# Transformer layer with sparse top-k attention, latent attention, gating and norms

A Trainium2 kernel in raw Bass, and a series of changes to it. Each change is traced through the code, then its result is given.

The kernel is hand-scheduled: `schedule()` builds one list, `ORDER`, and Act, Pool, DVE and PE each walk it and run their own part of every stage. SP loads 41 weight blocks into three raw slots; Act writes the high part and Pool or DVE the low part into a small ring, and PE multiplies in three passes. Projection jobs use `ps_j`, and Act and DVE empty it. Scores go to `ps_s`, transposed probabilities through `ps_t` into `pt`, and the value products into `ps_o`. Counting semaphores such as `job_mm`, `job_act`, `job_dve`, `t_mm` and `t_act` order the engines.

## The inputs

The reference program's inputs, by name, type and shape:

~~~text
x: float32 [1, 512, 1024]
meta_tokens: float32 [16, 1024]
ln_emb_g: float32 [1024]
ln_emb_b: float32 [1024]
w_in: float32 [1, 1024, 3560]
w_uq: float32 [1, 256, 768]
q_norm_g: float32 [1, 256]
w_ukv: float32 [1, 128, 1024]
kv_norm_g: float32 [1, 128]
rel_bias: float32 [32, 8]
w_out: float32 [1, 1024, 1024]
ln_post_g: float32 [1, 1024]
ln_post_b: float32 [1, 1024]
~~~

## The kernel

This version passes the check below. Parts that the changes do not touch are left out, as marked.

~~~python
import math
from contextlib import ExitStack
import concourse.bass as bass
import concourse.mybir as mybir
import numpy as np
F32 = mybir.dt.float32
F32R = mybir.dt.float32r
BF16 = mybir.dt.bfloat16
ALU = mybir.AluOpType
ACT = mybir.ActivationFunctionType
AX_X = mybir.AxisListType.X
P = 128
D = 1024
DC = D // P
META = 16
NQ = 512
T = META + NQ
QT = NQ // P
TILES = [(4, META), (0, P), (1, P), (2, P), (3, P)]
CUT = (512, 512, 512, 320)
HIGH_BY_DVE = (2, 4, 6)
HEADS = 8
HD = 64
PAIRS = HEADS // 2
ROPE = 32
QL = 256
KVL = 128
TOPK = 128
PICKED = TOPK - META
ROUNDS = PICKED // 8
BUCKETS = 32
ALPHA = 2.0 ** 0.25
LN_EPS = 1e-5
RMS_EPS = 1e-6
SCALE_A = HD ** -0.5
SCALE_B = (HD + ROPE) ** -0.5
SCALE_W = HEADS ** -0.5
MASKED = -float(2.0 ** 100)
FUTURE = -1e38
TAKEN = -3.4e38
QA, KA, VA, GA, QI, KI, WI, CQ, CKV, KPE, GB = 0, 512, 1024, 1536, 2048, 2560, 2624, 2632, 2888, 3016, 3048
CHUNKS = [(128 * j, min(128, T - 128 * j)) for j in range(5)]
NK = [META + 128 * (i + 1) for i in range(QT)]
POFF = [0, 144, 416, 816]
PW = 1344
SOFF = [800, 0, 1024, 272]
UNITS = [[3, 1, 0], [2]]
CO = [0, 512, 912, 1184, 1328]
IOFF = [896, 1024, 512, 0]
IW = 1280
VECW = 656
RING = 4
RAW = 3
BLOCKS = ([("cq", 0), ("cq", 1), ("ckv", 0), ("kpe", 0), ("ki", 0)] + [("qi", p) for p in range(PAIRS)]
          + [("gate", c) for c in range(DC)] + [("uqpe", 0), ("uv", 0), ("uqk", 1)])
BLOCKS += [("va", 0), ("va", 1), ("va", 2), ("va", 3), ("uqk", 3)]
for _p in range(PAIRS):
    BLOCKS += [("qa", _p), ("ka", _p)]
BLOCKS += [("out", g) for g in range(8)]
WIDE = {("cq", 0), ("ckv", 0), ("va", 0), ("va", 2)}
EXTRA = [("out", 4), ("out", 5)]
NB = {b: n for n, b in enumerate(BLOCKS)}
UP = [(("uv", 0), 4), (("uqk", 1), 0), (("uqk", 1), 3), (("uqk", 3), 0)]
SLOT, PREV = [], []
_pos, _owner = 0, {}
for _b in BLOCKS:
    if _b in WIDE and _pos % 2:
        _pos += 1
    if _b in EXTRA:
        SLOT.append(RING + EXTRA.index(_b))
        PREV.append(None)
        continue
    SLOT.append(_pos % RING)
    PREV.append(_owner.get(_pos % RING))
    _owner[_pos % RING] = len(SLOT) - 1
    _pos += 1
LOW_BY_DVE = [b in (("out", 0), ("out", 2), ("out", 4)) for b in BLOCKS]
def last_reader(b):
    kind, n = BLOCKS[b]
    return {"cq": ("cq", 0, 4), "ckv": ("ckv", 0, 4), "kpe": ("ckv", 0, 4), "ki": ("ki", 0, 1),
            "uqpe": ("qpe", 1, 1), "uv": ("kn", 0, 1), "uqk": ("kn", 2 if n == 1 else 3, 1), "va": ("va", n // 2, 4),
            "ka": ("ka", n, 1), "out": ("out", n, 3)}.get(kind, (kind, n, 0))
def schedule():
    order, loaded = [], [0]
    def need(block, extra=0):
        while loaded[0] < len(BLOCKS) and (loaded[0] <= NB[block] or extra):
            prev = PREV[loaded[0]]
            if (prev is not None and ("J",) + last_reader(prev) not in order
                    or BLOCKS[loaded[0]] in EXTRA and ("S", 2 * HEADS - 1) not in order):
                assert loaded[0] > NB[block], (block, BLOCKS[prev])
                break
            extra -= loaded[0] > NB[block]
            order.append(("W", loaded[0]))
            loaded[0] += 1
    def job(kind, n=0, m=0, extra=1):
        block = {"cq": ("cq", 1), "ckv": ("kpe", 0), "ki": ("ki", 0), "qpe": ("uqpe", 0), "uv": ("uv", 0),
                 "qn": UP[n % PAIRS][0], "kn": UP[n % PAIRS][0], "va": ("va", 2 * n + 1)}.get(kind, (kind, n))
        need(block)
        order.append(("J", kind, n, m))
        need(block, extra)
    for t in range(5):
        job("cq", 0, t)
    for t in range(5):
        job("ckv", 0, t)
        if t in (1, 4):
            order.append(("RES", t // 4))
    order.append(("RMS",))
    job("ki", 0, 0)
    job("ki", 0, 1)
    job("qi", 0)
    order.append(("RES", 2))
    job("qi", 1)
    order.append(("RES", 3))
    order.append(("LOW", 0))
    job("gate", 0)
    order.append(("LOW", 1))
    rounds = list(range(ROUNDS))
    for h in range(HEADS):
        order.append(("I", h))
        if h in (2, 4):
            job("gate", h // 2)
        if h in (1, 3):
            job("qi", h // 2 + 2)
    for c in range(3, DC):
        job("gate", c)
        order.append(("TOPK", rounds.pop(0)))
        if c in (3, 5):
            order.append(("TOPK", rounds.pop(0)))
    for g in range(2):
        job("qpe", g, 0)
        job("qpe", g, 1)
    order.append(("TOPK", rounds.pop(0)))
    for t in range(5):
        job("uv", 0, t)
    order.append(("ZERO",))
    job("qn", 0)
    job("kn", 0, 0)
    job("kn", 0, 1)
    va = [(g, t) for g in range(2) for t in range(5)]
    outs = [(g, t) for g in range(4) for t in range(QT)]
    for g in range(2 * HEADS):
        p = (g % HEADS) // 2
        more = p + 1 < PAIRS
        if g < HEADS:
            jobs = [("va", *va.pop(0)) for _ in range((2, 1, 1, 1, 2, 1, 2, 0)[g])]
            if g % 2 and more:
                jobs = [("qn", p + 1)] + jobs + [("kn", p + 1, 0), ("kn", p + 1, 1)]
            if g == HEADS - 1:
                jobs = [("qa", 0), ("ka", 0, 0), ("ka", 0, 1)]
        elif more:
            jobs = [("ka", p + 1, 0), ("ka", p + 1, 1)] if g % 2 else [("qa", p + 1)]
        else:
            jobs = [("out", *outs.pop(0)) for _ in range(6)]
        order += [("S", g), ("X", g)]
        values = [("PV", g - 2)] if g >= 2 else []
        if g < HEADS - 1:
            order += [("R", g)]
            if g == 0:
                order.append(("TOPK", rounds.pop(0)))
            if jobs[0][0] == "qn":
                job(*jobs.pop(0), extra=0)
            order += values
            between = jobs[-2:] if g % 2 and more else jobs[-1:]
            jobs = jobs[:-len(between)]
        elif not more:
            order += values
            job(*jobs.pop(0), extra=0)
            order += [("R", g)]
        else:
            order += [("R", g)]
        if g == HEADS - 1:
            order.append(("BIAS",))
        if g >= HEADS - 1:
            between = [] if more else [jobs.pop(), ]
        for j in jobs:
            job(*j, extra=int(j[0] == "out"))
        if g:
            order.append(("TP", g - 1))
        if HEADS - 1 <= g and more:
            order += values
        for j in between:
            job(*j, extra=int(j[0] == "out"))
        if g:
            order.append(("TQ", g - 1))
        need(BLOCKS[0], 2)
        if g < HEADS and rounds:
            order.append(("TOPK", rounds.pop(0)))
        if g == HEADS - 3:
            assert not rounds
            order.append(("MASK",))
        if g == 2 * HEADS - 3:
            order += [("MIX", c) for c in (4, 5, 6, 7)]
        if g == 2 * HEADS - 2:
            order += [("MIX", 0), ("MIX", 1)]
    order += [("TP", 2 * HEADS - 1), ("PV", 2 * HEADS - 2), ("TQ", 2 * HEADS - 1), ("MIX", 2)]
    while outs:
        job("out", *outs.pop(0))
    order.append(("PV", 2 * HEADS - 1))
    need(("out", 5))
    order += [("EARLY", 0), ("EARLY", 1), ("MIX", 3)]
    for t in range(QT):
        job("out", 4, t)
        job("out", 5, t)
        order.append(("LNA", t))
        if t:
            order.append(("LNC", t - 1))
        job("out", 6, t)
        job("out", 7, t)
        order.append(("LNB", t))
    order.append(("LNC", QT - 1))
    return order
ORDER = schedule()
JOBS = [s[1:] for s in ORDER if s[0] == "J"]
NJ = {j: n for n, j in enumerate(JOBS)}
EMPTY = {"cq": (1, 0), "ckv": (1, 0), "ki": (2, 2), "qi": (2, 2), "gate": (1, 0), "qpe": (0, 1), "uv": (1, 0),
         "qn": (1, 1), "kn": (1, 1), "va": (1, 0), "qa": (2, 2), "ka": (4, 4), "out": (0, 1)}
BY_ACT, BY_DVE = [0], [0]
for _j in JOBS:
    BY_ACT.append(BY_ACT[-1] + EMPTY[_j[0]][0])
    BY_DVE.append(BY_DVE[-1] + EMPTY[_j[0]][1])
BLOCK_OF = {"cq": lambda n, m: [("cq", 0), ("cq", 1)], "ckv": lambda n, m: [("ckv", 0), ("kpe", 0)],
            "ki": lambda n, m: [("ki", 0)], "qpe": lambda n, m: [("uqpe", 0)], "uv": lambda n, m: [("uv", 0)],
            "qn": lambda n, m: [UP[n][0]], "kn": lambda n, m: [UP[n][0]],
            "va": lambda n, m: [("va", 2 * n), ("va", 2 * n + 1)]}
MIXED = [s[1] for s in ORDER if s[0] == "MIX"]
LAST_JOB = [NJ[last_reader(_b)] for _b in range(len(BLOCKS))]
LAST_IN_JOB = max(n for n, j in enumerate(JOBS) if j[0] != "out")
TOPK_OPS = 2 * QT
def build(nc, x, meta, ln_emb_g, ln_emb_b, rel_bias, ln_post_g, ln_post_b, weights, gains, onehot, cos_t,
          sin_t, out):
    bias_dram = nc.dram_tensor("bias_by_distance", (HEADS, P, VECW), F32, kind="Internal").ap()
    ctx = ExitStack()
    with ctx:
        def sb(name, shape, dt=F32, into=None):
            return (into or ctx).enter_context(nc.sbuf_tensor(name, shape, dt))
        def sem(name):
            return ctx.enter_context(nc.semaphore(name))
# ... lines 238 to 300 left out
        ps_s = ctx.enter_context(nc.psum_tensor("ps_s", [P, 1536], F32))
        ps_t = ctx.enter_context(nc.psum_tensor("ps_t", [P, 1024], F32))
        ps_o = ctx.enter_context(nc.psum_tensor("ps_o", [P, 512], F32))
        ps_j = ctx.enter_context(nc.psum_tensor("ps_j", [P, 2, 512], F32))
# ... lines 305 to 368 left out
        def hbank(c):
            return (ps_s[:, 512:1024], ps_o[:, :], ps_t[:, 512:1024], ps_j[:, 1, :])[c % 4]
        def lbank(k):
            return (ps_s if k % 2 == 0 else ps_t)[:, 0:T]
        def cells(buf, b):
            kind = BLOCKS[b][0]
            rows = {"uv": 7, "uqk": 6 if BLOCKS[b][1] == 1 else 3}.get(kind, DC)
            cols = {"kpe": 72, "ki": HD}.get(kind, P)
            return buf[:, 0:rows, 0:cols]
        def raw_of(b):
            return cells(raw[:, b % RAW, :, :], b)
        def ring_of(high, b):
            buf, slot = (wh if high else wl), SLOT[b]
            if slot >= RING:
                buf, slot = (wxh if high else wxl), slot - RING
            return cells(buf[:, :, slot * P:slot * P + P], b)
        def low_made(eng, b):
            eng.wait_ge(w_low, LOW_BY_DVE[:b + 1].count(False))
            if any(LOW_BY_DVE[:b + 1]):
                eng.wait_ge(w_low_dve, LOW_BY_DVE[:b + 1].count(True))
        def slot_free(eng, b):
            if PREV[b] is not None:
                eng.wait_ge(job_mm, LAST_JOB[PREV[b]] + 1)
            if SLOT[b] >= RING:
                eng.wait_ge(s_neg, 4 * HEADS)
        def low_part(eng, b, done):
            eng.wait_ge(w_high, b + 1)
            slot_free(eng, b)
            eng.tensor_tensor(ring_of(False, b), raw_of(b), ring_of(True, b).bitcast(F32),
                              ALU.subtract).then_inc(done, 1)
        def high_part(act, b):
            act.wait_ge(raw_in[b % RAW], 16 * (b // RAW + 1))
            slot_free(act, b)
            act.activation(ring_of(True, b), raw_of(b), ACT.Copy).then_inc(w_high, 1)
        def q_free(act, kind, n):
            if kind == "qi" and n >= 2:
                act.wait_ge(i_mm, 3 * (2 * n - 2))
            if kind == "qa":
                act.wait_ge(i_mm, 3 * HEADS)
                if n >= 2:
                    act.wait_ge(s_mm, 2 * (HEADS + 2 * n - 2))
        def k_free(act, n):
            if n:
                act.wait_ge(s_mm, 2 * (HEADS + 2 * n))
            else:
                act.wait_ge(s_mm, 2 * HEADS)
                act.wait_ge(job_mm, NJ["kn", PAIRS - 1, 1] + 1)
                act.wait_ge(rope_t, 2)
                act.wait_ge(low_dve, 5)
                act.wait_ge(qpe_in, 32 * PAIRS)
        block = ctx.enter_context(nc.Block())
        @block.sync
        def _(sp):
# ... lines 422 to 427 left out
            for b in range(len(BLOCKS)):
                if b >= RAW:
                    low_made(sp, b - RAW)
                sp.dma_start(raw_of(b), cells(weights[b], b)).then_inc(raw_in[b % RAW], 16)
                if b == 3:
                    sp.dma_start(cos_sb[:, :], cos_t).then_inc(tab_in, 16)
                    sp.dma_start(sin_sb[:, :], sin_t).then_inc(tab_in, 16)
                if b == 5:
                    sp.wait_ge(vec_cp, 2)
                    sp.dma_start(bias_dram, vec_sb.unsqueeze(1).broadcast_to((HEADS, P, VECW))).then_inc(vec_out, 16)
                if b == 4:
                    sp.wait_ge(x_t, DC + 1)
                    sp.dma_start(emb_g, ln_emb_g.partition_broadcast(P)).then_inc(emb_in, 16)
                    sp.dma_start(emb_b, ln_emb_b.partition_broadcast(P)).then_inc(emb_in, 16)
            sp.wait_ge(t_mm, 6 * HEADS)
            sp.dma_start(post_g, ln_post_g[0].partition_broadcast(P)).then_inc(post_in, 16)
            sp.dma_start(post_b, ln_post_b[0].partition_broadcast(P)).then_inc(post_in, 16)
            for t in range(QT):
                for s, done in ((slice(CUT[t], D), y_done), (slice(0, CUT[t]), y_pool)):
                    sp.wait_ge(done, t + 1)
# ... lines 448 to 450 left out
        def _(pool):
# ... lines 452 to 465 left out
            for stage, *arg in ORDER:
                if stage == "W":
                    if not LOW_BY_DVE[arg[0]]:
                        low_part(pool, arg[0], w_low)
                elif stage == "RES":
# ... lines 471 to 497 left out
        def _(act):
            def spread_bias(h):
                src = bass.AP(bias_dram.tensor, h * P * VECW, [[VECW - 1, P], [1, T]])
                act.dma_start(bias[:, h, :], src).then_inc(bias_in[h], 16)
            for n in range(6):
                if n < 5:
# ... lines 504 to 530 left out
            for stage, *arg in ORDER:
# ... lines 532 to 534 left out
                elif stage == "J":
# ... lines 536 to 540 left out
                    if kind == "cq":
                        r = CHUNKS[m][1]
                        act.activation(low[0:r, m, 0:QL], bank[0:r, 0:QL], ACT.Copy).then_inc(job_act, 1)
                    elif kind == "ckv":
                        r = CHUNKS[m][1]
                        act.activation(low[0:r, m, QL:QL + 200], bank[0:r, 0:200], ACT.Copy).then_inc(job_act, 1)
                    elif kind == "ki":
                        for v in range(2):
                            act.activation(ki[HD * v:HD * v + HD, v, 264 * m:264 * m + 264], bank[0:HD, 0:264],
                                           ACT.Copy).then_inc(job_act, 1)
                    elif kind in ("qi", "qa"):
                        q_free(act, kind, n)
                        for e in range(2):
                            act.activation(qs[0:HD, n % 2, e, :], bank[HD * e:HD * e + HD, :], ACT.Copy,
                                           scale=SCALE_A).then_inc(job_act, 1)
                    elif kind == "gate":
                        if n == 0:
                            act.wait_ge(vec_out, 16)
                        act.activation(mix[:, n, :], bank, ACT.Silu).then_inc(job_act, 1)
                    elif kind == "uv":
                        r = CHUNKS[m][1]
                        act.activation(v_b[0:r, m, :], bank[0:r, :], ACT.Copy).then_inc(job_act, 1)
                    elif kind == "qn":
                        act.wait_ge(rope_t, n // 2 + 1)
                        if n:
                            act.wait_ge(s_mm, 4 * n)
                        for e in range(2):
                            r = 32 * ((2 * n + e) % 4)
                            act.dma_start(q_b[HD:HD + 32, e, :], qpe[r:r + 32, n // 2, :]).then_inc(qpe_in, 16)
                        act.activation(q_b[0:HD, 0, :], bank[0:HD, :], ACT.Copy).then_inc(job_act, 1)
                    elif kind == "kn":
                        if n:
                            act.wait_ge(s_mm, 4 * n)
                        act.activation(k_b[0:HD, 0, 264 * m:264 * m + 264], bank[0:HD, 0:264],
                                       ACT.Copy).then_inc(job_act, 1)
                    elif kind == "va":
                        r = CHUNKS[m][1]
# ... lines 578 to 580 left out
                        act.activation(v_a[0:r, m, 256 * n:256 * n + 256], bank[0:r, 0:256],
                                       ACT.Copy).then_inc(job_act, 1)
                    elif kind == "ka":
                        k_free(act, n)
                        for e in range(2):
                            for v in range(2):
                                act.activation(ks[HD * v:HD * v + HD, e, v, 264 * m:264 * m + 264],
                                               bank[HD * e:HD * e + HD, 0:264], ACT.Copy).then_inc(job_act, 1)
                elif stage == "BIAS":
                    act.wait_ge(vec_out, 16)
                    act.wait_ge(s_mm, 2 * HEADS)
                    act.wait_ge(job_mm, NJ["kn", PAIRS - 1, 1] + 1)
                    act.wait_ge(rope_t, 2)
                    act.wait_ge(low_dve, 5)
# ... lines 595 to 615 left out
                elif stage == "I":
                    h = arg[0]
                    for u in range(3):
                        act.wait_ge(i_mm, 3 * h + u + 1)
                        if h >= 2:
                            act.wait_ge(i_add, 4 * (h - 1))
                        elif h == 0 and u == 0:
                            act.wait_ge(low_t, 4)
                        w = (512, 512, 256)[u]
                        act.activation(pr[:, h % 2, 512 * u:512 * u + w], ps_s[:, 512 * u:512 * u + w],
                                       ACT.Relu).then_inc(i_relu, 1)
                elif stage == "X":
                    g = arg[0]
                    k = g % 2
                    if HEADS <= g < 2 * HEADS - 1:
                        spread_bias(g - HEADS + 1)
                    for n, i in enumerate(UNITS[0] + UNITS[1]):
                        act.wait_ge(s_neg, 2 * g + (1 if n < 3 else 2))
                        if n == 0 and 2 <= g <= HEADS:
                            act.wait_ge(t_mm, 3 * (g - 1))
                        if n == 0 and g >= 2:
                            act.wait_ge(r_done, 2 * (g - 1))
                        if n == 0 and g < 2:
                            act.wait_ge(i_add, 4 * HEADS)
                        dst = pr[:, k, POFF[i]:POFF[i] + NK[i]]
                        src = ps_s[:, SOFF[i]:SOFF[i] + NK[i]] if g < HEADS else dst
                        act.activation(dst, src, ACT.Exp, bias=nm[:, k, n:n + 1],
                                       scale=SCALE_B if g < HEADS else 1.0,
                                       accum_out=den[:, k, n:n + 1]).then_inc(e_done, 1)
                elif stage == "TP":
                    g = arg[0]
                    k = g % 2
                    act.wait_ge(t_mm, 3 * g + 1)
                    if g >= 2:
                        act.wait_ge(o_mm, g - 1)
                    act.activation(pt[:, k, 0:512], ps_t[:, 0:512], ACT.Copy).then_inc(t_act, 1)
                elif stage == "TQ":
                    g = arg[0]
                    k = g % 2
                    act.wait_ge(t_mm, 3 * g + 3)
                    act.activation(pt[:, k, CO[2] + META:CO[2] + META + 256], ps_t[:, 0:256], ACT.Copy)
                    act.activation(pt[:, k, CO[3] + META:CO[3] + META + P], ps_t[:, 256:384],
                                   ACT.Copy).then_inc(t_act, 1)
                elif stage == "MIX":
                    c = arg[0]
                    act.wait_ge(o_mix, PAIRS + 1 + c if c < 4 else c - 3)
                    act.wait_ge(job_mm, LAST_IN_JOB + 1)
                    act.activation(hh[:, c, 0:NQ], mix[:, c, :], ACT.Copy).then_inc(mix_h, 1)
# ... lines 664 to 673 left out
        def _(dve):
# ... lines 675 to 677 left out
            for n in range(6):
                if n < 5:
                    t, r = TILES[n]
                    src = x_meta if t == 4 else res[:, t, :]
                    dve.wait_ge(x_in[t], 16)
                    dve.bn_stats(st[0:r, t, 0, :], src[0:r, 0:512]).then_inc(bn_s, 1)
                    dve.bn_stats(st[0:r, t, 1, :], src[0:r, 512:1024]).then_inc(bn_s, 1)
                if n:
                    u, q = TILES[n - 1]
# ... lines 687 to 706 left out
            for c in range(DC):
                if c in HIGH_BY_DVE:
                    dve.wait_ge(h_aff, c + 1)
                    dve.tensor_copy(hh[:, c, META:T], tmp[:, c % 2, :]).then_inc(h_high, 1)
                    dve.wait_ge(h_high, len([d for d in HIGH_BY_DVE if d <= c]))
                else:
                    dve.wait_ge(h_high_act, c + 1 - len([d for d in HIGH_BY_DVE if d <= c]))
                dve.tensor_tensor(hl[:, c, META:T], tmp[:, c % 2, :], hh[:, c, META:T].bitcast(F32),
                                  ALU.subtract).then_inc(h_low, 1)
            for stage, *arg in ORDER:
                if stage == "W":
                    if LOW_BY_DVE[arg[0]]:
                        low_part(dve, arg[0], w_low_dve)
                elif stage == "J":
# ... lines 721 to 725 left out
                    if kind in ("cq", "ckv"):
                        r, k, w = CHUNKS[m][1], int(kind == "ckv"), (KVL if kind == "ckv" else QL)
                        a = low[0:r, m, QL * k:QL * k + w]
                        dve.wait_ge(job_act, BY_ACT[j + 1])
                        if kind == "cq" and m == 0:
                            dve.wait_ge(made, 6)
                        if k or m:
                            dve.wait_ge(ssq, 5 * k + m)
                        dve.tensor_tensor_reduce(tmp[0:r, 1, 0:w], a, a, 1.0, 0.0, ALU.mult, ALU.add,
                                                 sq[0:r, k, m:m + 1]).then_inc(ssq, 1)
                    elif kind == "ki":
                        dve.wait_ge(job_act, BY_ACT[j + 1])
                        s = slice(264 * m, 264 * m + 264)
                        for v in range(2):
                            dve.tensor_tensor(ki[HD - HD * v:P - HD * v, v, s], bank[0:HD, 0:264],
                                              ki[HD * v:HD * v + HD, v, s].bitcast(F32),
                                              ALU.subtract).then_inc(job_dve, 1)
                    elif kind in ("qi", "qa"):
                        for e in range(2):
                            dve.wait_ge(job_act, BY_ACT[j] + e + 1)
                            dve.scalar_tensor_tensor(out=qs[HD:P, n % 2, e, :], in0=bank[HD * e:HD * e + HD, :],
                                                     scalar=SCALE_A, in1=qs[0:HD, n % 2, e, :].bitcast(F32),
                                                     op0=ALU.mult, op1=ALU.subtract).then_inc(job_dve, 1)
                    elif kind == "qpe":
                        tab = sin_sb if m else cos_sb
                        dve.wait_ge(tab_in, 32)
                        if n and not m:
                            dve.wait_ge(rope_t, n)
                        dve.tensor_tensor(tmp[:, m, :], bank, tab[:, META:T], ALU.mult).then_inc(job_dve, 1)
                        if m:
                            dve.wait_ge(job_dve, BY_DVE[j + 1])
                            dve.tensor_tensor(qpe[:, n, :], tmp[:, 0, :], tmp[:, 1, :], ALU.add).then_inc(rope_t, 1)
                    elif kind == "qn":
                        if n:
                            dve.wait_ge(s_mm, 4 * n)
                        dve.tensor_copy(q_b[0:HD, 1, :], bank[HD:P, :]).then_inc(job_dve, 1)
                    elif kind == "kn":
                        if n:
                            dve.wait_ge(s_mm, 4 * n)
                        dve.tensor_copy(k_b[0:HD, 1, 264 * m:264 * m + 264], bank[HD:P, 0:264]).then_inc(job_dve, 1)
                    elif kind == "ka":
                        s = slice(264 * m, 264 * m + 264)
                        for e in range(2):
                            dve.wait_ge(job_act, BY_ACT[j] + 2 * e + 2)
                            for v in range(2):
                                dve.tensor_tensor(ks[HD - HD * v:P - HD * v, e, v, s],
                                                  bank[HD * e:HD * e + HD, 0:264],
                                                  ks[HD * v:HD * v + HD, e, v, s].bitcast(F32),
                                                  ALU.subtract).then_inc(job_dve, 1)
                    elif kind == "out":
                        y = res[:, m, 256 * (n % 4):256 * (n % 4) + 256]
                        if n == 0:
                            dve.wait_ge(res_done, 2 * m + 2)
# ... lines 779 to 784 left out
                elif stage == "RMS":
                    dve.wait_ge(root, 7)
                    dve.reciprocal(rq[:, :, :], rq[:, :, :]).then_inc(ssq, 1)
                    dve.wait_ge(ssq, 11)
                    for t, (_, r) in enumerate(CHUNKS):
                        for k, (a, b) in enumerate([(0, QL), (QL, QL + KVL)]):
                            dve.tensor_scalar(low[0:r, t, a:b], low[0:r, t, a:b], rq[0:r, k, t:t + 1], None,
                                              ALU.mult).then_inc(ssq, 1)
# ... lines 793 to 896 left out
                elif stage == "PV" and arg[0] % 2:
                    g = arg[0]
                    c = (g // 2 + 4) % 8
                    dve.wait_ge(o_mm, g + 1)
                    dve.wait_ge(job_act, BY_ACT[NJ["gate", c, 0] + 1])
                    dve.tensor_tensor(mix[:, c, :], ps_o[:, :], mix[:, c, :], ALU.mult).then_inc(o_mix, 1)
                elif stage == "MIX":
# ... lines 904 to 931 left out
        def _(pe):
# ... lines 933 to 952 left out
            def passes(dst, weights, states, rows, flip=False, ready=None, part=(True, True)):
                (wa, wb), (ha, hb) = weights, states
                n, count = 0, 3 * len(rows)
                for r in rows:
                    if ready:
                        ready(r)
                    for w, h in ((wa, ha), (wa, hb), (wb, ha)):
                        a, b = (h(r), w(r)) if flip else (w(r), h(r))
                        last = pe.matmul(dst, a, b, start=n == 0 and part[0], stop=n == count - 1 and part[1])
                        n += 1
                return last
            def both(high, low_, f):
                return (lambda r: f(high, r)), (lambda r: f(low_, r))
            def output_part(n, m, start, end):
                high, low_, s = wh, wl, SLOT[NB["out", n]] * P
                if s >= RING * P:
                    high, low_, s = wxh, wxl, s - RING * P
                base = 4 if n < 4 else 0
                def ready(i):
                    pe.wait_ge(mix_h, MIXED.index(base + i) + 1)
                    pe.wait_ge(mix_l, MIXED.index(base + i) + 1)
                dst = ps_j[:, NJ["out", n, m] % 2, 0:256].rearrange("p (a n) -> p a n", a=2)
                return passes(dst, both(high, low_, lambda x, i: x[:, 2 * i:2 * i + 2, s:s + P]),
                              both(hh, hl, lambda x, i: x[:, base + i, m * P:m * P + P]), range(start, end),
                              flip=True, ready=ready if n in (0, 4, 5) and m == 0 else None, part=(start == 0, end == 4))
            for stage, *arg in ORDER:
                if stage == "EARLY":
                    n = 4 + arg[0]
                    j = NJ["out", n, 0]
                    pe.wait_ge(w_high, NB["out", n] + 1)
                    low_made(pe, NB["out", n])
                    pe.wait_ge(job_act, BY_ACT[j - 1])
                    pe.wait_ge(job_dve, BY_DVE[j - 1])
                    output_part(n, 0, 0, 3)
                elif stage == "J":
# ... lines 988 to 994 left out
                    if j >= 2:
                        pe.wait_ge(job_act, BY_ACT[j - 1])
                        if BY_DVE[j - 1]:
                            pe.wait_ge(job_dve, BY_DVE[j - 1])
# ... lines 999 to 1053 left out
                elif stage == "I":
                    h = arg[0]
                    if h == 0:
                        n = NJ["ki", 0, 1] + 1
                        pe.wait_ge(job_act, BY_ACT[n])
                        pe.wait_ge(job_dve, BY_DVE[n])
                        pe.wait_ge(low_act, 3)
                        pe.wait_ge(low_dve, 3)
                    if h % 2 == 0:
                        n = NJ["qi", h // 2, 0] + 1
                        pe.wait_ge(job_act, BY_ACT[n])
                        pe.wait_ge(job_dve, BY_DVE[n])
                    for u, tiles in enumerate([[3], [2, 0], [1]]):
# ... lines 1067 to 1075 left out
                elif stage == "S":
# ... lines 1077 to 1079 left out
                    if g < HEADS and e == 0:
                        n = NJ["kn", p, 1] + 1
                        pe.wait_ge(job_act, BY_ACT[n])
                        pe.wait_ge(job_dve, BY_DVE[n])
                        pe.wait_ge(qpe_in, 32 * (p + 1))
                        if p == 0:
                            pe.wait_ge(low_dve, 5)
                    if g >= HEADS and e == 0:
                        n = max(NJ["ka", p, 1], NJ["qa", p, 0]) + 1
                        pe.wait_ge(job_act, BY_ACT[n])
                        pe.wait_ge(job_dve, BY_DVE[n])
                        if p == 0:
                            pe.wait_ge(masked, QT + 1)
                    for u, tiles in enumerate(UNITS):
# ... lines 1094 to 1116 left out
                        last.then_inc(s_mm, 1)
                elif stage == "TP":
                    g = arg[0]
                    src = pr[:, g % 2, :]
                    pe.wait_ge(scaled, 4 * g + 4)
                    if g == 0:
# ... lines 1123 to 1126 left out
                    for i in range(QT):
                        last = pe.transpose(ps_t[:, i * P:(i + 1) * P], src[:, POFF[i]:POFF[i] + P], ident[:, :])
                    last.then_inc(t_mm, 1)
                    if g:
                        pe.wait_ge(t_dve, g)
                    for i in range(1, QT):
                        pe.transpose(ps_t[:, 512 + (i - 1) * P:512 + i * P], src[:, POFF[i] + P:POFF[i] + 2 * P],
                                     ident[:, :])
                    for i in range(QT):
                        a = POFF[i] + P * (i + 1)
                        last = pe.transpose(ps_t[0:META, 896 + 32 * i:928 + 32 * i], src[96:P, a:a + META],
                                            ident[96:P, 96:P])
                    last.then_inc(t_mm, 1)
                elif stage == "TQ":
                    g = arg[0]
                    src = pr[:, g % 2, :]
                    pe.wait_ge(t_act, 2 * g + 1)
                    for n, (i, j) in enumerate([(2, 2), (3, 2), (3, 3)]):
                        a = POFF[i] + P * j
                        last = pe.transpose(ps_t[:, n * P:(n + 1) * P], src[:, a:a + P], ident[:, :])
                    last.then_inc(t_mm, 1)
                elif stage == "PV":
                    g = arg[0]
                    h, e, k = g % HEADS, g % 2, g % 2
                    v = v_b if g < HEADS else v_a
                    if g == 0:
                        pe.wait_ge(wi_cp, 1)
                        pe.wait_ge(job_act, BY_ACT[NJ["uv", 0, 4] + 1])
                    if g == HEADS:
                        pe.wait_ge(job_act, BY_ACT[NJ["va", 1, 4] + 1])
                    if e == 0 and g:
                        pe.wait_ge(o_mix, g // 2)
                    pe.wait_ge(t_act, 2 * g + 2)
                    pe.wait_ge(t_dve, g + 1)
                    for j, (t0, r) in enumerate(CHUNKS):
                        q0 = max(0, P * j - META)
                        last = pe.matmul(ps_o[HD * e:HD * e + HD, q0:NQ], v[0:r, j, HD * h:HD * h + HD],
                                         pt[0:r, k, CO[j]:CO[j] + NQ - q0], start=j == 0, stop=j == 4)
                    last.then_inc(o_mm, 1)
def weight_blocks(w_in, w_uq, w_ukv, w_out):
    got = np.zeros((len(BLOCKS), P, DC, P), np.float32)
    win = w_in[0].reshape(DC, P, -1).transpose(1, 0, 2)
    wout = w_out[0].reshape(DC, P, -1).transpose(1, 0, 2)
    wuq = w_uq[0].reshape(2, P, HEADS, HD + ROPE).transpose(1, 0, 2, 3)
    wukv = w_ukv[0].reshape(P, HEADS, 2 * HD)
    swap = [*range(ROPE // 2, ROPE), *range(ROPE // 2)]
    for b, (kind, n) in enumerate(BLOCKS):
        if kind == "kpe":
            got[b, :, :, 0:32] = win[:, :, KPE:KPE + 32]
# ... lines 1176 to 1199 left out
def tables():
    half = BUCKETS // 2
    k = np.arange(VECW)
    dist = np.maximum(np.where(k <= T, NK[-1] - P - k, NK[-1] - P + VECW - k), 0)
    far = half + (np.log(np.maximum(dist, 1).astype(np.float32) / np.float32(half))
                  / np.float32(math.log(128 / half)) * np.float32(BUCKETS - half)).astype(np.int32)
    bucket = np.where(dist < half, dist, np.minimum(far, BUCKETS - 1))
    onehot = (np.arange(BUCKETS)[:, None] == bucket[None, :]).astype(np.float32)
    freq = np.float32(10000.0) ** (-np.arange(0, ROPE, 2, dtype=np.float32) / np.float32(ROPE))
    ang = np.arange(T, dtype=np.float32)[None, :] * freq.astype(np.float32)[:, None]
    cos, sin = np.cos(ang), np.sin(ang)
    return onehot, np.tile(np.concatenate([cos, cos]), (4, 1)), np.tile(np.concatenate([-sin, sin]), (4, 1))
NAMES = ["x", "meta_tokens", "ln_emb_g", "ln_emb_b", "rel_bias", "ln_post_g", "ln_post_b"]
def kernel(**inputs):
# ... lines 1214 to 1223 left out
    args = [nc.dram_tensor(n, a.shape, mybir.dt.from_np(a.dtype), kind="ExternalInput").ap()
            for n, a in arrays.items()]
    out = nc.dram_tensor("out", (1, NQ, D), F32, kind="ExternalOutput").ap()
# ... lines 1227 to 1230 left out
~~~

## The check

Each version is built for the chip and then run in the instruction-level simulator with its race detector on. The run must end, and the outputs must be finite and agree with the reference within bounds. A version can fail by a data race (a PSUM bank conflict among them), a semaphore race, a deadlock, NaN or inf, wrong values, a read of memory that it has not written, or a refusal by the build. The simulator fills memory that was never written with NaN and refuses most reads of bytes that still belong to an earlier tile.

## Change 1, to the kernel above

This one passes the check and is taken as given; a later change starts from it.

~~~diff
--- before.py
+++ after.py
@@ -102,15 +102,11 @@
         job("cq", 0, t)
     for t in range(5):
         job("ckv", 0, t)
-        if t in (1, 4):
-            order.append(("RES", t // 4))
     order.append(("RMS",))
     job("ki", 0, 0)
     job("ki", 0, 1)
     job("qi", 0)
-    order.append(("RES", 2))
     job("qi", 1)
-    order.append(("RES", 3))
     order.append(("LOW", 0))
     job("gate", 0)
     order.append(("LOW", 1))
@@ -121,10 +117,12 @@
             job("gate", h // 2)
         if h in (1, 3):
             job("qi", h // 2 + 2)
+        if h % 2:
+            order.append(("RES", h // 2))
     for c in range(3, DC):
         job("gate", c)
         order.append(("TOPK", rounds.pop(0)))
-        if c in (3, 5):
+        if c % 2:
             order.append(("TOPK", rounds.pop(0)))
     for g in range(2):
         job("qpe", g, 0)
@@ -160,8 +158,6 @@
             if jobs[0][0] == "qn":
                 job(*jobs.pop(0), extra=0)
             order += values
-            between = jobs[-2:] if g % 2 and more else jobs[-1:]
-            jobs = jobs[:-len(between)]
         elif not more:
             order += values
             job(*jobs.pop(0), extra=0)
@@ -170,18 +166,12 @@
             order += [("R", g)]
         if g == HEADS - 1:
             order.append(("BIAS",))
-        if g >= HEADS - 1:
-            between = [] if more else [jobs.pop(), ]
         for j in jobs:
             job(*j, extra=int(j[0] == "out"))
+        if HEADS - 1 <= g and more:
+            order += values
         if g:
             order.append(("TP", g - 1))
-        if HEADS - 1 <= g and more:
-            order += values
-        for j in between:
-            job(*j, extra=int(j[0] == "out"))
-        if g:
-            order.append(("TQ", g - 1))
         need(BLOCKS[0], 2)
         if g < HEADS and rounds:
             order.append(("TOPK", rounds.pop(0)))
@@ -192,7 +182,7 @@
             order += [("MIX", c) for c in (4, 5, 6, 7)]
         if g == 2 * HEADS - 2:
             order += [("MIX", 0), ("MIX", 1)]
-    order += [("TP", 2 * HEADS - 1), ("PV", 2 * HEADS - 2), ("TQ", 2 * HEADS - 1), ("MIX", 2)]
+    order += [("PV", 2 * HEADS - 2), ("TP", 2 * HEADS - 1), ("MIX", 2)]
     while outs:
         job("out", *outs.pop(0))
     order.append(("PV", 2 * HEADS - 1))
@@ -435,7 +425,7 @@
                 if b == 5:
                     sp.wait_ge(vec_cp, 2)
                     sp.dma_start(bias_dram, vec_sb.unsqueeze(1).broadcast_to((HEADS, P, VECW))).then_inc(vec_out, 16)
-                if b == 4:
+                if b == 6:
                     sp.wait_ge(x_t, DC + 1)
                     sp.dma_start(emb_g, ln_emb_g.partition_broadcast(P)).then_inc(emb_in, 16)
                     sp.dma_start(emb_b, ln_emb_b.partition_broadcast(P)).then_inc(emb_in, 16)
@@ -649,9 +639,6 @@
                     if g >= 2:
                         act.wait_ge(o_mm, g - 1)
                     act.activation(pt[:, k, 0:512], ps_t[:, 0:512], ACT.Copy).then_inc(t_act, 1)
-                elif stage == "TQ":
-                    g = arg[0]
-                    k = g % 2
                     act.wait_ge(t_mm, 3 * g + 3)
                     act.activation(pt[:, k, CO[2] + META:CO[2] + META + 256], ps_t[:, 0:256], ACT.Copy)
                     act.activation(pt[:, k, CO[3] + META:CO[3] + META + P], ps_t[:, 256:384],
@@ -741,8 +728,8 @@
                                               ki[HD * v:HD * v + HD, v, s].bitcast(F32),
                                               ALU.subtract).then_inc(job_dve, 1)
                     elif kind in ("qi", "qa"):
+                        dve.wait_ge(job_act, BY_ACT[j + 1])
                         for e in range(2):
-                            dve.wait_ge(job_act, BY_ACT[j] + e + 1)
                             dve.scalar_tensor_tensor(out=qs[HD:P, n % 2, e, :], in0=bank[HD * e:HD * e + HD, :],
                                                      scalar=SCALE_A, in1=qs[0:HD, n % 2, e, :].bitcast(F32),
                                                      op0=ALU.mult, op1=ALU.subtract).then_inc(job_dve, 1)
@@ -764,9 +751,9 @@
                             dve.wait_ge(s_mm, 4 * n)
                         dve.tensor_copy(k_b[0:HD, 1, 264 * m:264 * m + 264], bank[HD:P, 0:264]).then_inc(job_dve, 1)
                     elif kind == "ka":
+                        dve.wait_ge(job_act, BY_ACT[j + 1])
                         s = slice(264 * m, 264 * m + 264)
                         for e in range(2):
-                            dve.wait_ge(job_act, BY_ACT[j] + 2 * e + 2)
                             for v in range(2):
                                 dve.tensor_tensor(ks[HD - HD * v:P - HD * v, e, v, s],
                                                   bank[HD * e:HD * e + HD, 0:264],
@@ -1137,9 +1124,6 @@
                         last = pe.transpose(ps_t[0:META, 896 + 32 * i:928 + 32 * i], src[96:P, a:a + META],
                                             ident[96:P, 96:P])
                     last.then_inc(t_mm, 1)
-                elif stage == "TQ":
-                    g = arg[0]
-                    src = pr[:, g % 2, :]
                     pe.wait_ge(t_act, 2 * g + 1)
                     for n, (i, j) in enumerate([(2, 2), (3, 2), (3, 3)]):
                         a = POFF[i] + P * j
~~~

## Change 2, on top of change 1

~~~diff
--- before.py
+++ after.py
@@ -74,7 +74,7 @@
     PREV.append(_owner.get(_pos % RING))
     _owner[_pos % RING] = len(SLOT) - 1
     _pos += 1
-LOW_BY_DVE = [b in (("out", 0), ("out", 2), ("out", 4)) for b in BLOCKS]
+LOW_BY_DVE = [n >= NB["qa", 1] and b not in (("out", 1), ("out", 3)) for n, b in enumerate(BLOCKS)]
 def last_reader(b):
     kind, n = BLOCKS[b]
     return {"cq": ("cq", 0, 4), "ckv": ("ckv", 0, 4), "kpe": ("ckv", 0, 4), "ki": ("ki", 0, 1),
@@ -728,8 +728,8 @@
                                               ki[HD * v:HD * v + HD, v, s].bitcast(F32),
                                               ALU.subtract).then_inc(job_dve, 1)
                     elif kind in ("qi", "qa"):
-                        dve.wait_ge(job_act, BY_ACT[j + 1])
                         for e in range(2):
+                            dve.wait_ge(job_act, BY_ACT[j] + e + 1)
                             dve.scalar_tensor_tensor(out=qs[HD:P, n % 2, e, :], in0=bank[HD * e:HD * e + HD, :],
                                                      scalar=SCALE_A, in1=qs[0:HD, n % 2, e, :].bitcast(F32),
                                                      op0=ALU.mult, op1=ALU.subtract).then_inc(job_dve, 1)
@@ -751,9 +751,9 @@
                             dve.wait_ge(s_mm, 4 * n)
                         dve.tensor_copy(k_b[0:HD, 1, 264 * m:264 * m + 264], bank[HD:P, 0:264]).then_inc(job_dve, 1)
                     elif kind == "ka":
-                        dve.wait_ge(job_act, BY_ACT[j + 1])
                         s = slice(264 * m, 264 * m + 264)
                         for e in range(2):
+                            dve.wait_ge(job_act, BY_ACT[j] + 2 * e + 2)
                             for v in range(2):
                                 dve.tensor_tensor(ks[HD - HD * v:P - HD * v, e, v, s],
                                                   bank[HD * e:HD * e + HD, 0:264],
~~~

The change gives DVE the low parts of most blocks from `("qa", 1)` on, and makes the `qi`, `qa` and `ka` subtractions wait per half on `job_act`. Two things are to be checked: whether each `low_part` on DVE waits only for work that does not depend on later DVE stages, and whether each per-half `job_act` count covers the part of `qs` or `ks` then read.

`LOW_BY_DVE` is now true for blocks 27 to 33, 35 and 37 to 40. `low_part` waits for `w_high`, for `job_mm` at `LAST_JOB[PREV[b]] + 1`, and for the extra slots, in place of `job_mm`, for `s_neg`. `need` stops at a block until `("J",) + last_reader(prev)` is in the list: `("qa", 1)` takes the slot of `("va", 3)`, so it follows job `("va", 1, 4)`. PE's job `j` waits for jobs up to `j - 2`. `("out", 5)` follows `("out", 4)`, which already waits on DVE for the same `s_neg` count, 32. Every such wait points backwards in `ORDER`. `low_made` splits its count by the same list, 27 and 7 at block 33.

For `qi` and `qa`, count `BY_ACT[j] + e + 1` is Act's copy into `qs[0:HD, n % 2, e, :]`, the operand DVE reads. For `ka`, `BY_ACT[j] + 2 * e + 2` covers both `v` copies of half `e`. Act's remaining copies read `bank` partitions 64 to 127 while DVE reads 0 to 63. The Trainium skill's PSUM page lets two engines use different 32-partition quadrants of one bank together.

Verdict: it passes the check.

Result: the version passed the check.

## Change 3, on top of change 2

~~~diff
--- before.py
+++ after.py
@@ -74,7 +74,7 @@
     PREV.append(_owner.get(_pos % RING))
     _owner[_pos % RING] = len(SLOT) - 1
     _pos += 1
-LOW_BY_DVE = [n >= NB["qa", 1] and b not in (("out", 1), ("out", 3)) for n, b in enumerate(BLOCKS)]
+LOW_BY_DVE = [b in (("out", 0), ("out", 2), ("out", 4)) for b in BLOCKS]
 def last_reader(b):
     kind, n = BLOCKS[b]
     return {"cq": ("cq", 0, 4), "ckv": ("ckv", 0, 4), "kpe": ("ckv", 0, 4), "ki": ("ki", 0, 1),
@@ -721,9 +721,9 @@
                         dve.tensor_tensor_reduce(tmp[0:r, 1, 0:w], a, a, 1.0, 0.0, ALU.mult, ALU.add,
                                                  sq[0:r, k, m:m + 1]).then_inc(ssq, 1)
                     elif kind == "ki":
-                        dve.wait_ge(job_act, BY_ACT[j + 1])
                         s = slice(264 * m, 264 * m + 264)
                         for v in range(2):
+                            dve.wait_ge(job_act, BY_ACT[j] + v + 1)
                             dve.tensor_tensor(ki[HD - HD * v:P - HD * v, v, s], bank[0:HD, 0:264],
                                               ki[HD * v:HD * v + HD, v, s].bitcast(F32),
                                               ALU.subtract).then_inc(job_dve, 1)
~~~

The change returns `LOW_BY_DVE` to three `out` blocks and lets each `ki` subtraction on DVE wait for its own ScalarE copy instead of both. Two things are to be checked: whether `BY_ACT[j] + v + 1` covers the half of `ki` that DVE reads, and whether DVE and ScalarE may both be reading `bank[0:HD, 0:264]` at that point.

Job `("ki", 0, 0)` has number 10, behind five `cq` and five `ckv` jobs, so `BY_ACT[j]` is 10. Act's copy `v` writes `ki[HD * v:HD * v + HD, v, ...]` and brings `job_act` to 11 and then 12. DVE's subtraction `v` reads that same half and writes the other 64 partitions of plane `v`. Count `BY_ACT[j] + v + 1` therefore covers the SBUF operand. The restored `LOW_BY_DVE` is read alike by both low-part branches and by `low_made`.

Both of Act's copies read `bank[0:HD, 0:264]`, and so do both subtractions. At `job_act` 11 DVE may start `v = 0`, while Act's copy `v = 1` is complete only at 12. The deleted wait asked for 12; the new one leaves these two reads unordered. Both touch partitions 0 to 63 of one bank, quadrants 0 and 1. The Trainium skill's PSUM page counts reads against reads as a collision there: the hardware does not arbitrate, raises an error, and colliding reads mostly return wrong data.

Verdict: it fails with a data race.

Result: the version failed with a data race.

~~~text
PsumBankConflict: PSUM bank conflict (core 0): DVE READ(ps_j) and the earlier Activation READ(ps_j) both use PSUM bank 6, partitions 0-31, and nothing orders them: the earlier instruction is Activation instruction #46 and engine DVE is only synchronized with Activation instructions through #45. Two engines may not access one 2048-byte PSUM bank within the same 32-partition quadrant at the same time, reads included and whether or not their bytes overlap (here partitions 0-63 on Activation and 0-63 on DVE): the bank is one single-ported RAM per partition and the hardware does not arbitrate. On trn2 the NEFF runs to completion and NRT reports TRAINIUM_NC_ERROR_TYPE_PSUM_COLLISION (NRT_EXEC_COMPLETED_WITH_ERR, code 1004), a colliding read can return corrupted data and a colliding Activation or DVE write is mostly dropped; measured for every pairing of a PE write, an Activation read or write and a DVE read or write in one block, clean across quadrants and across banks. Order the two with a semaphore wait, or put them on different banks. (neuron-cc's scheduler fences such pairs, in a pass concourse does not run; Tile serializes the accesses to each PSUM bank.)
[cut]
~~~

## Change 4, on top of change 2

~~~diff
--- before.py
+++ after.py
@@ -74,7 +74,7 @@
     PREV.append(_owner.get(_pos % RING))
     _owner[_pos % RING] = len(SLOT) - 1
     _pos += 1
-LOW_BY_DVE = [n >= NB["qa", 1] and b not in (("out", 1), ("out", 3)) for n, b in enumerate(BLOCKS)]
+LOW_BY_DVE = [b in (("out", 0), ("out", 2), ("out", 4)) for b in BLOCKS]
 def last_reader(b):
     kind, n = BLOCKS[b]
     return {"cq": ("cq", 0, 4), "ckv": ("ckv", 0, 4), "kpe": ("ckv", 0, 4), "ki": ("ki", 0, 1),
@@ -166,6 +166,8 @@
             order += [("R", g)]
         if g == HEADS - 1:
             order.append(("BIAS",))
+        if g >= HEADS - 1:
+            need(BLOCKS[0], 2)
         for j in jobs:
             job(*j, extra=int(j[0] == "out"))
         if HEADS - 1 <= g and more:
~~~

The change returns `LOW_BY_DVE` to three `out` blocks and adds a `need(BLOCKS[0], 2)` before the jobs of each step from `HEADS - 1` on. Two things are to be checked: whether each block loaded earlier has its slot's last reader ahead of it in `ORDER`, and whether Act and Pool, waiting in `slot_free` or on `raw_in`, hold back nothing those waits depend on.

`need(BLOCKS[0], 2)` emits at most two `W` entries and stops at a block while `("J",) + last_reader(prev)` is missing. At step 7 blocks 0 to 27 are out and `("qa", 0)` has just been placed. Block 28 reuses the slot of block 24, last read by `("kn", 3, 1)` in step 5; block 29 reuses that of block 25, last read by `("qa", 0, 0)`. In steps 8 to 14 the new call stops at once. At step 15 it emits `("out", 4)` and `("out", 5)`, whose extra slots require `("S", 15)`, already placed.

Before block 28, Act's `BIAS` waits for `job_mm` past `("kn", 3, 1)`. For block 29, PE's `("qa", 0, 0)` needs `job_act` and `job_dve` only for jobs up to two earlier. For the extras, Act's `X` at `g = 15` has already asked `s_neg` for 32, which is `4 * HEADS`. SP loads blocks 28, 29, 37 and 38 after the low parts of 25, 26, 34 and 35, whose `W` entries stand earlier. Pool, or DVE for block 37, then needs Act's `w_high` from the same `W`. All these waits point backwards.

Verdict: it passes the check.

Result: the version passed the check.

## Change 5, to the kernel above

~~~diff
--- before.py
+++ after.py
@@ -649,9 +649,6 @@
                     if g >= 2:
                         act.wait_ge(o_mm, g - 1)
                     act.activation(pt[:, k, 0:512], ps_t[:, 0:512], ACT.Copy).then_inc(t_act, 1)
-                elif stage == "TQ":
-                    g = arg[0]
-                    k = g % 2
                     act.wait_ge(t_mm, 3 * g + 3)
                     act.activation(pt[:, k, CO[2] + META:CO[2] + META + 256], ps_t[:, 0:256], ACT.Copy)
                     act.activation(pt[:, k, CO[3] + META:CO[3] + META + P], ps_t[:, 256:384],
@@ -1137,9 +1134,6 @@
                         last = pe.transpose(ps_t[0:META, 896 + 32 * i:928 + 32 * i], src[96:P, a:a + META],
                                             ident[96:P, 96:P])
                     last.then_inc(t_mm, 1)
-                elif stage == "TQ":
-                    g = arg[0]
-                    src = pr[:, g % 2, :]
                     pe.wait_ge(t_act, 2 * g + 1)
                     for n, (i, j) in enumerate([(2, 2), (3, 2), (3, 3)]):
                         a = POFF[i] + P * j
~~~

The change moves the `TQ` bodies of Act and PE into their `TP` branches, while `schedule()` still emits `TQ`. Two things are to be checked: whether Act and PE, alternating through `t_mm` and `t_act` inside one `TP`, wait only for work already reachable, and whether `ps_t[:, 0:512]` and `pt` are overwritten only after their earlier readers finish.

Inside one `TP`, PE brings `t_mm` to `3 * g + 1`, then, after `pe.wait_ge(t_dve, g)`, one further, and then waits for `t_act` at `2 * g + 1`. Act gives that count after `t_mm` at `3 * g + 1` and `o_mm` at `g - 1`, and only then waits for `3 * g + 3`, which PE's three last transposes give. `o_mm` at `g - 1` asks for `PV` up to `g - 2`, placed in step `g`, while `TP` `g` comes after that step. Each wait is met by something earlier.

PE rewrites `ps_t[:, 0:384]` only after `t_act` at `2 * g + 1`, the end of Act's copy of `ps_t[:, 0:512]`. Act's writes to `pt[:, k, ...]` follow its `o_mm` wait, so `PV` `g - 2`, the earlier user of that `k`, has read it. Through step 7, `PV` `g` asks `t_act` for `2 * g + 2` before `TP` `g + 1`. In the other steps, PE keeps every wait between the old `TQ` place and the next `TP`, with equal counts, and Act's copies only move earlier in its FIFO queue.

Verdict: it passes the check.

Result: the version passed the check.
